# A change to a kernel

A Trainium2 kernel in raw Bass. Each change is traced through the code before it is run; then its result is given, and at the end why.

## The inputs

From the reference program:

~~~python
D_MODEL = 1024
BATCH = 1
SEQ = 512
DEPTH = 2
HEAD_DIM = 64
N_EVEN = (DEPTH + 1) // 2
N_ODD = DEPTH // 2
A_HEADS = D_MODEL // (4 * HEAD_DIM)
B_HEADS = D_MODEL // (2 * HEAD_DIM)
IDX_HEADS = 8
IDX_DIM = 64
TOPK_MAX = 256
C_HEADS = D_MODEL // HEAD_DIM
C_KV_HEADS = C_HEADS // 4
WINDOW = 128
FFN_HIDDEN = ((8 * D_MODEL // 3 + 255) // 256) * 256
Q_BLOCK = 128
NORM_EPS = 1e-6
EVEN_SIZES = (A_HEADS * 2 * HEAD_DIM,
              A_HEADS * 2 * HEAD_DIM,
              A_HEADS * 2 * HEAD_DIM,
              B_HEADS * HEAD_DIM,
              HEAD_DIM,
              HEAD_DIM,
              IDX_HEADS * IDX_DIM,
              IDX_DIM,
              IDX_HEADS)
EVEN_COLS = sum(EVEN_SIZES)
ODD_SIZES = (C_HEADS * HEAD_DIM, C_KV_HEADS * HEAD_DIM, C_KV_HEADS * HEAD_DIM)
ODD_COLS = sum(ODD_SIZES)
N_MIXERS = 2
N_A_LAYERS = (DEPTH + N_MIXERS - 1) // N_MIXERS
N_B_LAYERS = DEPTH // N_MIXERS
SSM_EXPAND = 2
D_INNER = SSM_EXPAND * D_MODEL
def setup_inputs(seed=0):
    out = dict(first_inputs(seed))
    for name, value in second_inputs(seed + 1).items():
        if name != "x":
            out[name + "_2"] = value
    return out
def setup_inputs(seed=0):
    import zlib
    import numpy as np
    out = dict(_drawn_inputs(seed))
    spreads = {}
    factors = {'norm_mix': 2.715,
     'norm_ffn': 4.725,
     'qn_a': 8.0,
     'kn_a': 8.0,
     'lam_q1': 5.867,
     'lam_k1': 8.0,
     'lam_q2': 5.776,
     'lam_k2': 8.0,
     'subln_a': 8.0,
     'qn_b': 8.0,
     'kn_b': 8.0,
     'qn_c': 8.0,
     'kn_c': 8.0,
     'sinks_c': 45.48,
     'cv_norm_2': 68.178,
     'cv_b_pw1_2': 162.968,
     'cv_dw_b_2': 200.0,
     'cv_ln_b_2': 114.229,
     'cv_b_pw2_2': 83.731,
     'ssm_norm_2': 5.618,
     'ssm_conv_b_2': 8.0,
     'ssm_d_2': 57.224,
     'ssm_gate_norm_2': 8.0,
     'cv_ln_g_2': 48.234,
     'ffn_norm_2': 6.909}
    for name, (base, spread) in spreads.items():
        noise = np.random.default_rng([zlib.crc32(name.encode()), seed]).standard_normal(out[name].shape)
        drawn = base * np.exp(spread * noise) if base else spread * noise
        out[name] = __import__('jax').numpy.asarray(drawn.astype(out[name].dtype))
    for name, factor in factors.items():
        out[name] = (out[name] * factor).astype(out[name].dtype)
    return out
~~~

## The kernel

This version passes the check below. Parts that the changes do not touch are left out, as marked.

~~~python
import math
from contextlib import ExitStack
import concourse.bass as bass
from concourse import mybir
ALU = mybir.AluOpType
ACT = mybir.ActivationFunctionType
AX_X = mybir.AxisListType.X
F32 = mybir.dt.float32
F32R = mybir.dt.float32r
P = 128
S = 512
NT = S // P
D = 1024
DC = D // P
HD = 64
F = 2816
FC = F // P
SLOT_W = 256
SLOT_K = 8
# ... lines 20 to 26 left out
TAPS = 31
PE_TAPS = [7, 7, 7, 7, 7, 9, 14, 15]
POOL_TAPS = [4, 4, 4, 4, 4, 4, 5, 5]
# ... lines 30 to 100 left out
def build(nc, t, out, sublayers=8):
    with ExitStack() as ctx:
# ... lines 103 to 115 left out
        h_hi = place("h_hi", [P, DC, S], F32R)
        h_lo = place("h_lo", [P, DC, S], F32R)
        w_raw = [place(f"w_raw{j}", [P, SLOT_K, SLOT_W]) for j in range(2)]
        w_hi = [place(f"w_hi{j}", [P, SLOT_K, SLOT_W], F32R) for j in range(2)]
        w_lo = [place(f"w_lo{j}", [P, SLOT_K, SLOT_W], F32R) for j in range(2)]
# ... lines 121 to 123 left out
        ident = place("ident", [P, P])
        ones = place("ones", [P, P])
# ... lines 126 to 128 left out
        after = place("after", [P, P])
        dist_off = base[0]
        dist = place("dist", [P, S])
# ... lines 132 to 144 left out
        tmp = [place(f"tmp{j}", [P, S]) for j in range(2)]
        sq = [place(f"sq{j}", [P, S]) for j in range(2)]
# ... lines 147 to 192 left out
        norm_col = place("norm_col", [P, NT])
# ... lines 194 to 232 left out
        bank = [ctx.enter_context(nc.psum_tensor(f"bank{j}", [P, S], F32)) for j in range(8)]
# ... lines 234 to 239 left out
        w_used = sem("w_used")
# ... lines 241 to 262 left out
        h_rounded = sem("h_rounded")
        h_ready = sem("h_ready")
# ... lines 265 to 280 left out
        y_ready = sem("y_ready")
# ... lines 282 to 288 left out
        yb_ready = sem("yb_ready")
# ... lines 290 to 350 left out
        o_ylow = sem("o_ylow")
        xg_rounded = sem("xg_rounded")
        xg_ready = sem("xg_ready")
# ... lines 354 to 401 left out
        SCAN_FILL = [20 * s for s in range(13)] + [256, 272, 280, 288, 296, 304]
        OUT_ORDER = [(0, 0), (1, 0), (0, 1), (1, 1), (2, 0), (2, 1), (3, 0), (3, 1)]
        OUT_LAST = [2, 3, 5, 7]
        def scan_parts(s):
            lo, hi = SCAN_FILL[s], SCAN_FILL[s + 1]
# ... lines 407 to 433 left out
        def col_range(name, j, n):
            r = ROWS[name] + j
            return cols[:, r:r + n]
# ... lines 437 to 443 left out
        H_BASE = {0: 0, 1: 8, 2: 16, 3: 24, 4: 32, 6: 40, "ln": 48, 8: 56}
        LATE = {5: 0, 7: 1}
# ... lines 446 to 466 left out
        def _(sp):
# ... lines 468 to 476 left out
            for j, name in enumerate(["qn_a", "kn_a", "qn_b", "kn_b", "qn_c", "kn_c"]):
                r = ROWS["qk_gain"] + j
                sp.dma_start(rows[r:r + 1, 0, :].rearrange("o (a d) -> o a d", a=2),
                             t[name].unsqueeze(1).to_broadcast([1, 2, HD])).then_inc(params_in, 16)
# ... lines 481 to 519 left out
            def load_swiglu(f):
# ... lines 521 to 530 left out
                with sp.Fori(0, 2) as i:
                    for j in range(6):
                        g, k0 = divmod(j, 3)
                        nk = 8 if k0 < 2 else FC - 16
# ... lines 535 to 657 left out
        def _(pool):
# ... lines 659 to 688 left out
            def odd_units():
# ... lines 690 to 697 left out
                def even_out(u):
# ... lines 699 to 702 left out
                    pool.tensor_tensor(p, p, pinv[:, e:e + 2].unsqueeze(2).to_broadcast([P, 2, w]), ALU.mult).then_inc(o_evened, 1)
# ... lines 704 to 708 left out
            def low_part(n, parity, nk, width):
                for m in range(2):
                    half = slice(width // 2 * m, width // 2 * m + width // 2)
                    pool.wait_ge(w_rounded, n * 2 + (m + 1))
                    pool.tensor_tensor(w_lo[parity][:, 0:nk, half], w_raw[parity][:, 0:nk, half],
                                       w_hi[parity][:, 0:nk, half].bitcast(F32), ALU.subtract).then_inc(w_split, 1)
            taps_in = [0]
            def pool_taps(c):
                tap = lambda k: cols[:, ROWS["dw_w"] + DC * k + c:ROWS["dw_w"] + DC * k + c + 1]
                acc = sq[c % 2]
                k0 = TAPS - POOL_TAPS[c]
# ... lines 720 to 724 left out
                pool.tensor_scalar(acc[:], u_pad[:, c, k0:k0 + S], tap(k0), None, ALU.mult).then_inc(own_tap_in, 1)
# ... lines 726 to 783 left out
        def ssm_pe(pe, take, freed, one_cm, slot_cm, h_chunk, follows):
# ... lines 785 to 800 left out
            def piece(d, f):
# ... lines 802 to 824 left out
                else:
                    hi, lo = w_hi[n % 2][:, f, P * m:P * m + P], w_lo[n % 2][:, f, P * m:P * m + P]
                    if kind == "out":
                        s_hi, s_lo, last = gh[:, f, :, :], gl[:, f, :, :], False
                    else:
                        s_hi, s_lo, last = h_hi[:, f, :], h_lo[:, f, :], f == SLOT_K - 1
# ... lines 831 to 833 left out
                if f == SLOT_K - 1:
                    ins.then_inc(w_used, 1)
                    if turned(d - 2):
                        turn(d - 2)
            def chunk_products(u):
                g, i = divmod(u, NT)
                tok = slice(P * i, P * i + P)
                pe.wait_ge(conv_silu, 6 * g + 6)
                take(7, cb_masked, u + 1)
                pe.matmul(bank[7][:, 0:P], b_cm[g % 2][:, tok], c_cm[g % 2][:, tok], start=True, stop=True).then_inc(cb_summed, 1)
# ... lines 844 to 916 left out
            for j, (m, k) in enumerate(OUT_ORDER):
# ... lines 918 to 922 left out
                slot_cm(n, n % 2, lambda c: gh[:, c, :, :], lambda c: gl[:, c, :, :], dst, k0=SLOT_K * k,
                        first=k == 0, last=k == 1)
            assert follows(5) == 5
        def odd_pe(pe, take, slot_cm, half_cm, slot_tok, h_chunk):
            n0, U = SLOT["odd"], O_UNITS
            def sums(j):
# ... lines 929 to 931 left out
                if j < KV_HEADS:
                    pe.matmul(bank[b][:], head_ones[:], sq[j % 2][:], start=True, stop=True).then_inc(o_summed, 1)
# ... lines 934 to 938 left out
            def query_part(f):
# ... lines 940 to 945 left out
                hi, lo = w_hi[n % 2][:, k, P * m:P * m + P], w_lo[n % 2][:, k, P * m:P * m + P]
# ... lines 947 to 949 left out
                if k == SLOT_K - 1:
                    ins.then_inc(w_used, 1)
            def scores(u):
                hp, i, w = o_tile(u)
                k0 = P * max(i - 1, 0)
# ... lines 955 to 958 left out
                for t_, b in enumerate(o_score_banks(u)):
                    lo = HD * t_
                    ins = pe.matmul(bank[b][:, 0:w], cq[lo:lo + HD, hp, P * i:P * i + P], ck[lo:lo + HD, hp // 2, k0:k0 + w],
                                    start=True, stop=True)
                ins.then_inc(o_scored, 1)
            def turn(u):
# ... lines 965 to 967 left out
                for q in range(2 * w // P):
                    ins = pe.transpose(bank[5][:, P * q:P * q + P], o_prob[u % 4][:, P * q:P * q + P], ident[:])
                ins.then_inc(o_turned, 1)
            def weigh(u):
                last, g, i, w = o_tail(u)
                if not last:
# ... lines 974 to 976 left out
                take(2, o_ylow, NT * g + i + 1)
# ... lines 978 to 982 left out
            slot_cm(n0, n0 % 2, lambda k: h_hi[:, k, :], lambda k: h_lo[:, k, :],
                    [take(O_BANK[j], o_normed, j + 1) for j in range(2)], before=h_chunk(2))
# ... lines 985 to 1013 left out
        def cv_pe(pe, take, freed, slot_cm, h_chunk, out_project, follows):
# ... lines 1015 to 1023 left out
            def mean_part(c):
# ... lines 1025 to 1027 left out
                ins = pe.matmul(bank[4][:], ones[:], v_cm[:, c, :], start=c == 0, stop=c == DC - 1)
                if c == DC - 1:
                    ins.then_inc(mean_summed, 1)
            for j in range(4):
                for q, by in enumerate((glu_done, sig_done)):
                    dst = [take(2 * q + m, by, 2 * j + m + 1) for m in range(2)]
                    slot_cm(n0 + 2 * j + q, (n0 + 2 * j + q) % 2, lambda k: h_hi[:, k, :], lambda k: h_lo[:, k, :], dst,
                            before=h_chunk(6) if j == 0 and q == 0 else None)
                    if 2 * j + q >= 2:
                        conv_taps(2 * j + q - 2)
                    if 2 * j + q >= 5:
                        mean_part(2 * j + q - 5)
            conv_taps(6)
            mean_part(3)
            conv_taps(7)
            for c in range(4, DC):
                mean_part(c)
            z0, r = SQ_BASE["ln"], ROOT_BASE["ln"]
            take(0, root_done, r + 1)
            for c in range(DC):
# ... lines 1048 to 1054 stand in the diff
            def take(b, by, count):
                if freed[b] is not None:
                    pe.wait_ge(*freed[b])
                freed[b] = (by, count)
                return bank[b]
            def slot_cm(n, parity, src_hi, src_lo, dst, nk=SLOT_K, k0=0, first=True, last=True, before=None, widths=(P, P)):
                def three(m, k):
                    hi, lo = w_hi[parity][:, k, P * m:P * m + P], w_lo[parity][:, k, P * m:P * m + P]
                    pe.matmul(dst[m][:], hi, src_hi(k0 + k), start=first and k == 0, stop=False)
                    pe.matmul(dst[m][:], hi, src_lo(k0 + k), start=False, stop=False)
                    ins = pe.matmul(dst[m][:], lo, src_hi(k0 + k), start=False, stop=last and k == nk - 1)
                    if k == nk - 1:
                        ins.then_inc(w_used, 1)
# ... lines 1068 to 1076 stand in the diff
                    for k in range(nk):
                        three(m, k)
            def half_cm(n, m, dst):
                pe.wait_ge(w_split, 2 * n + m + 1)
                for k in range(SLOT_K):
                    hi, lo = w_hi[n % 2][:, k, P * m:P * m + P], w_lo[n % 2][:, k, P * m:P * m + P]
                    pe.matmul(dst[:], hi, h_hi[:, k, :], start=k == 0, stop=False)
                    pe.matmul(dst[:], hi, h_lo[:, k, :], start=False, stop=False)
                    ins = pe.matmul(dst[:], lo, h_hi[:, k, :], start=False, stop=k == SLOT_K - 1)
                ins.then_inc(w_used, 1)
            def one_cm(n, dst, before=None, middle=None):
# ... lines 1088 to 1100 stand in the diff
                pe.wait_ge(w_split, 2 * n + 2)
# ... lines 1102 to 1108 stand in the diff
                        pe.matmul(dst[i], a_lo_, b_hi_, start=False, stop=False)
                        ins = pe.matmul(dst[i], a_hi_, b_lo_, start=False, stop=k == SLOT_K - 1)
                    if i % 2 == 1:
# ... lines 1112 to 1118 stand in the diff
                    pe.matmul(bank[4][:], ones[:], tmp[0][:], start=True, stop=False)
# ... lines 1120 to 1144 stand in the diff
                if g % 2 == 0 and half == 0:
                    take(7, ada_copied, g // 2 + 1)
                    if g >= 2:
                        pe.wait_ge(ada_added, g // 2)
                pe.wait_ge(ada_full[buf], 16 * (len(users) + 1))
                at = SLOT_W * (g % 2)
                for j in range(4):
                    ins = pe.matmul(bank[7][32 * j:32 * j + 32, at:at + SLOT_W],
                                    cond[:, 4 * half + j:4 * half + j + 1].to_broadcast([P, 32]), ada_w[buf][:, j, :],
                                    start=half == 0, stop=half == 1)
                ins.then_inc(ada_used, 1)
            def ada_columns(b):
                pe.wait_ge(ada_copied, b + 1)
# ... lines 1158 to 1167 left out
            pe.transpose(bank[5][:, 0:n], rows[0:n, 0, :], ident[0:n, 0:n]).then_inc(rows_t, 1)
            freed[5] = (cols_ready, 1)
            for c in range(DC):
                take(c % 4, x_ready, c + 1)
                for i in range(NT):
                    ins = pe.transpose(bank[c % 4][:, P * i:P * i + P], x_tok[:, i, P * c:P * c + P], ident[:])
# ... lines 1174 to 1183 left out
            def later_rows():
                pe.wait_ge(params_later, 16 * N_LATER_LOADS)
                take(5, cols_ready, NSTACK)
                for s in range(1, NSTACK):
                    n = STACK_ROWS[s]
                    ins = pe.transpose(bank[5][:, P * (s - 1):P * (s - 1) + n], rows[0:n, s, :], ident[0:n, 0:n])
# ... lines 1190 to 1192 left out
                pe.matmul(bank[6][:, 0:1], ones[0:1, :], lam_val[:], start=True, stop=True).then_inc(lam_s, 1)
            def project(parts, nh, base_slot, qk_sq0, qk_root0, qk0, plain0, after_slot=None, mid_slot=None):
# ... lines 1195 to 1197 left out
                def head_sums():
# ... lines 1199 to 1201 left out
                    if 1 <= r - qk_root0 <= 8:
                        for i in range(NT):
                            ins = pe.matmul(bank[4][:, 2 * i:2 * i + 2], sq[z % 2][:, P * i:P * i + P], head_ones[:, 0:P:HD],
# ... lines 1205 to 1207 left out
                    pe.matmul(bank[4][:], head_ones[:], sq[z % 2][:], start=True, stop=True).then_inc(sq_summed, 1)
                for s, part in enumerate(parts):
                    n = base_slot + s
                    banks = (chunk % 4, (chunk + 1) % 4)
                    before = h_chunk(nh) if s == 0 else None
# ... lines 1213 to 1218 left out
                    elif part[0] == "tok":
# ... lines 1220 to 1224 left out
                        slot_tok(n, dst, width, before, lambda: mid_slot(s))
# ... lines 1226 to 1260 left out
            def out_project(base_slot, x_base, src_hi, src_lo, kslots=1, before=None, then_norm=None):
                for m in range(4):
# ... lines 1263 to 1266 left out
                    for k in range(kslots):
                        n = base_slot + kslots * m + k
                        slot_cm(n, n % 2, src_hi, src_lo, dst, k0=SLOT_K * k, first=k == 0, last=k == kslots - 1,
                                before=before if m == 0 else None)
# ... lines 1271 to 1273 left out
            def swiglu(f, nh, then_norm):
# ... lines 1275 to 1294 left out
                def down_step(i, waits):
                    for g in range(2):
# ... lines 1297 to 1301 left out
                        for k0 in range(3):
                            j = 3 * g + k0
                            if m == 0:
                                pe.wait_ge(a_ready, m0 + min(8 * k0 + 8, FC) + AHEAD)
                            slot_cm(i * 6 + (n0 + j), (n0 + j) % 2, lambda k: a_hi[:, k, :], lambda k: a_lo[:, k, :],
                                    [bank[2 * g], bank[2 * g + 1]], nk=8 if k0 < 2 else FC - 16, k0=8 * k0,
                                    first=k0 == 0, last=k0 == 2)
# ... lines 1309 to 1314 left out
            def attention():
                pe.wait_ge(qk_normed, 13)
                pe.wait_ge(plain_copied, 11)
                def scores(n):
# ... lines 1319 to 1323 left out
                    for t_ in range(2):
                        lo = HD * t_
                        ins = pe.matmul(bank[b + t_][:, 0:w], a[lo:lo + HD, q, P * i:P * i + P], k_[lo:lo + HD, 0:w],
                                        start=True, stop=True)
                    ins.then_inc(s_summed, 1)
                def turn(n):
# ... lines 1330 to 1332 left out
                    if diff:
                        take(4, pt_copied, n + 1)
                        for j in range(i + 1):
                            ins = pe.transpose(bank[4][:, P * j:P * j + P], src[:, 0, P * j:P * j + P], ident[:])
                    else:
                        places = dsa_turn_banks(i)
                        for b in sorted({b for b, _ in places}):
                            take(b, pt_copied, n + 1)
                        for t_, (b, at) in enumerate(places):
                            for j in range(i + 1):
                                ins = pe.transpose(bank[b][:, at + P * j:at + P * j + P], src[:, t_, P * j:P * j + P], ident[:])
                    ins.then_inc(p_turned, 1)
                def diff_values(n):
                    _, i, h, w = att_unit(n)
# ... lines 1347 to 1354 left out
                def dsa_values(d):
                    i = DSA_TILES[d]
                    pe.wait_ge(pt_copied, N_DIFF + 4 * d + 4)
                    take(6, y_ready, d + 1)
# ... lines 1359 to 1363 left out
                def tile_back(k):
                    pe.wait_ge(yb_scaled, k + 1)
                    take(5, yb_ready, k + 1)
                    for c in range(4):
                        ins = pe.transpose(bank[5][:, P * c:P * c + P], y_raw[k][:, P * c:P * c + P], ident[:])
# ... lines 1369 to 1386 left out
            def index_scores(v):
# ... lines 1388 to 1391 left out
                lo = HD * (h % 2)
                pe.matmul(bank[b][:, 0:w], iq[lo:lo + HD, h // 2, P * i:P * i + P], ik[lo:lo + HD, 0:w],
                          start=True, stop=True).then_inc(idx_summed, 1)
            def after_even(s):
                ada_block(ADA_FIRST + s)
                if s == 2:
                    later_rows()
                if 4 <= s < 10:
                    pe.wait_ge(plain_copied, 7)
                    for v in range(4 * (s - 4), 4 * (s - 4) + 4):
                        index_scores(v)
            EVEN_PARTS = [("qk", "plain"), ("bv",), ("plain", "plain"), ("plain", "plain"), ("q", "q"), ("q", "q"),
                          ("q", "q"), ("q", "q"), ("qk", "qk"), ("qk", "qk"), ("tok", 256), ("tok", 256)]
            project(EVEN_PARTS, 0, 0, SQ_BASE["even"], ROOT_BASE["even"], 0, 0, after_even,
                    lambda s: ada_columns(ADA_FIRST + s - 1))
            attention()
# ... lines 1408 to 1420 stand in the diff
                ssm_pe(pe, take, freed, one_cm, slot_cm, h_chunk, follows)
            if n_sub > 5:
                swiglu(2, 5, follows(6))
            if n_sub > 6:
                cv_pe(pe, take, freed, slot_cm, h_chunk, out_project, follows)
            if n_sub > 7:
                swiglu(3, 7, 8)
            for c in range(DC):
                pe.wait_ge(h_scaled, h_made() + c + 1)
                take(c % 4, out_copied, c + 1)
                for i in range(NT):
                    ins = pe.transpose(bank[c % 4][:, P * i:P * i + P], stage[c % 4][:, P * i:P * i + P], ident[:])
                ins.then_inc(out_t, 1)
        def ssm_act(act, round_half):
# ... lines 1435 to 1437 left out
            act.wait_ge(w_used, 2 * n0 + 2)
# ... lines 1439 to 1445 left out
            def conv_act(d):
# ... lines 1447 to 1451 left out
                dst = tmp[d % 2] if kind == "x" else b_cm[g % 2] if kind == "b" else c_cm[g % 2]
                act.activation(dst[:], tmp[d % 2][:], ACT.Silu).then_inc(conv_silu, 1)
# ... lines 1454 to 1460 left out
            def gate_silu(d):
                kind, g, r, c = dense(d)
                j, m = divmod(r, 2)
                act.wait_ge(w_used, 2 * (n0 + 1 + d // 2) + m + 1)
# ... lines 1465 to 1521 left out
        def odd_act(act, round_half):
            n0, U = SLOT["odd"], O_UNITS
            def square(j):
                n, m = o_slot(j)
                act.wait_ge(w_used, 2 * n + m + 1)
                if j >= 2:
                    act.wait_ge(o_summed, j - 1)
                act.activation(sq[j % 2][:], bank[O_BANK[j]][:], ACT.Square).then_inc(o_squared, 1)
# ... lines 1530 to 1562 left out
            def round_y(u):
                last, g, i, w = o_tail(u)
# ... lines 1565 to 1575 left out
            for m in range(2):
                act.wait_ge(w_used, 2 * (n0 + 2) + m + 1)
# ... lines 1578 to 1602 left out
        def _(act):
# ... lines 1604 to 1613 left out
            def round_half(n, m):
# ... lines 1615 to 1618 left out
                nk = slot_rows(n)
                if m == 0:
                    act.wait_ge(w_full[n % 2], 16 * (loads_upto[n] + parts_of.get(n, 1)))
                if n >= 2:
                    whole = n - 2 in tok_slots or n in widths
                    act.wait_ge(w_used, 2 * (n - 2) + (2 if whole else m + 1))
                act.activation(w_hi[n % 2][:, 0:nk, half], w_raw[n % 2][:, 0:nk, half], ACT.Copy).then_inc(w_rounded, 1)
            def norm_squares(nn, c0=0, c1=DC):
                for c in range(c0, c1):
# ... lines 1628 to 1630 left out
                    act.activation(sq[c % 2][:] if c else tmp[0][:], x_cm[:, c, :], ACT.Square).then_inc(x_squared, 1)
            def gained(nn, c0, c1):
# ... lines 1633 to 1635 left out
                for c in range(c0, c1):
                    act.activation(h_hi[:, c, :], x_cm[:, c, :], ACT.Copy, scale=col(name, at + c)).then_inc(xg_rounded, 1)
# ... lines 1638 to 1656 left out
            def norm(nn):
# ... lines 1658 to 1661 left out
                for c in range(DC):
                    act.wait_ge(h_scaled, H_BASE[nn] + c + 1)
                    shift = mod[:, SHIFT_COL[nn] + c:SHIFT_COL[nn] + c + 1] if nn < 4 else 0.0
                    act.activation(h_hi[:, c, :], stage[c % 4][:], ACT.Identity, bias=shift).then_inc(h_rounded, 1)
            def project(parts, base_slot, sq0, root0, qk0, dests, after_slot=None, mid_slot=None):
# ... lines 1667 to 1679 left out
                for s, part in enumerate(parts):
                    n = base_slot + s
                    if part[0] in ("tok", "bv"):
                        for m in range(2):
                            act.wait_ge(w_used, 2 * n + m + 1)
# ... lines 1685 to 1694 left out
                    for m in range(2):
                        b = (2 * s + m) % 4
                        act.wait_ge(w_used, 2 * n + m + 1)
                        if part[m] in ("q", "qk"):
# ... lines 1699 to 1701 left out
                            act.activation(sq[z % 2][:], bank[b][:], ACT.Square).then_inc(sq_ready, 1)
# ... lines 1703 to 1719 left out
            def attention():
# ... lines 1721 to 1746 left out
                def square_y(k):
# ... lines 1748 to 1750 left out
                    act.activation(tmp[0][:], bank[5 + k % 2][:], ACT.Square).then_inc(y_squares, 1)
# ... lines 1752 to 1779 left out
            def swiglu(f, nn, then_norm):
                m0, n0 = FC * f, SLOT[f"gu{f}"]
                def round_in_loop(i, j, m):
# ... lines 1783 to 1786 left out
                    act.wait_ge(w_used, i * 4 + (2 * (n0 + j) + m + 1))
                    act.activation(w_hi[par][:, :, half], w_raw[par][:, :, half], ACT.Copy).then_inc(w_rounded, 1)
                with act.Fori(0, FC // 2) as i:
                    for q in range(2):
                        act.wait_ge(w_used, i * 4 + (2 * n0 + q + 1))
                        if nn in LATE:
                            act.wait_ge(g_scaled, i * 2 + (FC * LATE[nn] + q + 1))
                            act.activation(sq[q][:], sq[q][:], ACT.Silu).then_inc(silu_done, 1)
                        else:
                            act.wait_ge(gated, i * 2 + (m0 + q + AHEAD))
                            act.activation(sq[q][:], bank[q][:], ACT.Silu).then_inc(silu_done, 1)
# ... lines 1798 to 1816 left out
            act.activation(cond[:], col_range("c", 0, DC), ACT.Silu).then_inc(cond_ready, 1)
# ... lines 1818 to 1861 left out
            act.wait_ge(w_used, 2 * N_EVEN)
            attention()
            follows = lambda k: k if n_sub > k else 8
# ... lines 1865 to 1882 left out
            if n_sub > 6:
# ... lines 1884 to 1891 left out
                for c in range(DC):
                    if c % 2 == 0:
                        round_slots(SLOT["cv"] + c, 1)
                    act.wait_ge(w_used, 2 * (SLOT["cv"] + 2 * (c // 2) + 1) + c % 2 + 1)
# ... lines 1896 to 1906 left out
                for c in range(DC):
                    act.wait_ge(centred, c + 1)
                    act.wait_ge(sq_summed, z0 + c - 1)
                    act.activation(sq[(z0 + c) % 2][:], v_cm[:, c, :], ACT.Square).then_inc(sq_ready, 1)
                rms("ln", (sq_summed, z0 + DC), D, 1e-5)
                for c in range(DC):
                    act.wait_ge(h_scaled, H_BASE["ln"] + c + 1)
# ... lines 1914 to 1916 left out
                    act.activation(ln_hi[:, c, :], stage[c % 4][:], ACT.Copy).then_inc(h_rounded, 1)
# ... lines 1918 to 1922 left out
        def ssm_dve(dve, link):
# ... lines 1924 to 1939 left out
            def convolve(d):
                kind, g, r, c = dense(d)
                src_, acc = bank[d % 3], tmp[d % 2]
                dve.wait_ge(w_used, 2 * (n0 + 1) + d + 1)
# ... lines 1944 to 1965 left out
            def weights(u):
                for q in range(2):
# ... lines 1968 to 1970 left out
                    dve.tensor_tensor(e, e, cb_mask[u % 2][:].unsqueeze(1).to_broadcast([P, 4, P]), ALU.mult).then_inc(mix_ready, 1)
# ... lines 1972 to 2039 left out
        def cv_dve(dve, link):
# ... lines 2041 to 2043 left out
            def own_taps(c):
                v = v_cm[:, c, :]
                tap = lambda k: cols[:, ROWS["dw_w"] + DC * k + c:ROWS["dw_w"] + DC * k + c + 1]
                k0 = PE_TAPS[c]
# ... lines 2048 to 2057 left out
            def glu_pair(j):
                for c in (2 * j, 2 * j + 1):
                    dve.wait_ge(sig_done, c + 1)
                    dve.scalar_tensor_tensor(out=u_pad[:, c, pad:pad + S], in0=bank[c % 2][:], scalar=col("cv_b_pw1", c),
                                             in1=tmp[c % 2][:], op0=ALU.add, op1=ALU.mult).then_inc(glu_done, 1)
# ... lines 2063 to 2074 left out
        def odd_dve(dve, link):
# ... lines 2076 to 2120 left out
            def low_y(u):
                last, g, i, w = o_tail(u)
# ... lines 2123 to 2126 left out
                dve.tensor_tensor(oy_lo[:, hd, P * i:P * i + P], bank[2][:, 0:2 * P].rearrange("p (h q) -> p h q", q=P),
                                  oy_hi[:, hd, P * i:P * i + P].bitcast(F32), ALU.subtract).then_inc(o_ylow, 1)
# ... lines 2129 to 2142 left out
        def _(dve):
# ... lines 2144 to 2148 left out
            def rinv_recip(nn):
                dve.wait_ge(root_done, ROOT_BASE[f"n{nn}"] + 1)
                dve.reciprocal(norm_col[:], norm_col[:]).then_inc(rinv_ready, 1)
# ... lines 2152 to 2162 left out
            def norm_scale(ri, scale_chunk, low_chunk):
                for c in range(DC + 2):
                    if c < DC:
                        if c >= 4:
                            dve.wait_ge(h_ready, LOW[0] + c - 3)
                        scale_chunk(c, stage[c % 4], ri).then_inc(h_scaled, 1)
                    if c >= 2:
                        dve.wait_ge(h_rounded, LOW[0] + c - 1)
                        low_chunk(c - 2, stage[(c - 2) % 4]).then_inc(h_ready, 1)
# ... lines 2172 to 2177 left out
            def norm(nn):
# ... lines 2179 to 2182 left out
                def low_chunk(c, src):
                    if nn < 4:
                        return dve.scalar_tensor_tensor(
                            out=h_lo[:, c, :], in0=src[:], scalar=mod[:, SHIFT_COL[nn] + c:SHIFT_COL[nn] + c + 1],
                            in1=h_hi[:, c, :].bitcast(F32), op0=ALU.add, op1=ALU.subtract)
                    return dve.tensor_tensor(h_lo[:, c, :], src[:], h_hi[:, c, :].bitcast(F32), ALU.subtract)
# ... lines 2189 to 2204 left out
            def ada_add(b):
                dve.wait_ge(ada_col, b + 1)
                dve.tensor_tensor(mod[:, 4 * b:4 * b + 4], bank[7][:, 0:4], col_range("ada_b", 4 * b, 4), ALU.add
# ... lines 2208 to 2214 left out
            def add_squares(nn, c0, c1):
                for c in range(max(c0, 1), min(c1, DC - 1)):
                    dve.wait_ge(x_squared, DC * nn + c + 1)
                    if c >= 2:
                        dve.wait_ge(x_sq_added, 6 * nn + c - 1)
                    dve.tensor_tensor(tmp[0][:], tmp[0][:], sq[c % 2][:], ALU.add).then_inc(x_sq_added, 1)
            def gained_low(nn, c0, c1):
                name, at = NORM_GAIN[nn]
                for c in range(c0, c1):
                    dve.wait_ge(xg_rounded, DC * LATE[nn] + c + 1)
                    dve.scalar_tensor_tensor(out=h_lo[:, c, :], in0=x_cm[:, c, :], scalar=col(name, at + c),
                                             in1=h_hi[:, c, :].bitcast(F32), op0=ALU.mult, op1=ALU.subtract).then_inc(xg_ready, 1)
            def x_add(x0, gates, then_norm, bias=False, last_slots=lambda m: 0):
                for m in range(4):
                    if m >= 1:
                        add_squares(then_norm, 2 * m - 2, 2 * m)
                    for q in range(2):
                        c = 2 * m + q
# ... lines 2233 to 2241 stand in the diff
                    ri = rinv(f"n{nn}")
                    l0 = FC * LATE[nn]
                def gate_up(i):
                    if nn in LATE:
                        for q in range(2):
                            dve.wait_ge(w_used, i * 4 + (2 * n0 + q + 1))
                            dve.wait_ge(gated, i * 2 + (m0 + q + AHEAD - 1))
                            dve.tensor_tensor(sq[q][:], bank[q][:], ri[:], ALU.mult).then_inc(g_scaled, 1)
                        for q in range(2):
                            dve.wait_ge(silu_done, i * 2 + (m0 + q + 1))
                            dve.tensor_tensor(sq[q][:], sq[q][:], ri[:], ALU.mult).then_inc(s_scaled, 1)
                    for q in range(2):
                        dve.wait_ge(w_used, i * 4 + (2 * n0 + 2 + q + 1))
                        if nn in LATE:
# ... lines 2256 to 2259 left out
                        dve.tensor_tensor(tmp[q][:], sq[q][:], bank[2 + q][:], ALU.mult).then_inc(gated, 1)
                    for q in range(2):
                        dve.wait_ge(a_rounded, i * 2 + (m0 + q + 1))
                        hi = a_hi[:, bass.ds(i * 2 + q, 1), :].bitcast(F32)
                        dve.tensor_tensor(a_lo[:, bass.ds(i * 2 + q, 1), :], tmp[q][:].unsqueeze(1), hi, ALU.subtract
                                          ).then_inc(a_ready, 1)
                with dve.Fori(0, FC // 2) as i:
                    gate_up(i)
                n0 = SLOT[f"down{f}"]
                then_norm = 2 * f + 2
                for m in range(4):
                    if m >= 1:
                        add_squares(then_norm, 2 * m - 2, 2 * m)
                    for q in range(2):
                        c = 2 * m + q
                        dve.wait_ge(w_used, 2 * (n0 + 3 * m + 2) + q + 1)
                        if gate is None:
                            dve.tensor_tensor(x_cm[:, c, :], bank[c % 4][:], x_cm[:, c, :], ALU.add).then_inc(x_ready, 1)
# ... lines 2278 to 2284 stand in the diff
            dve.wait_ge(rows_t, 1)
            dve.tensor_copy(cols[:, 0:n], bank[5][:, 0:n]).then_inc(cols_ready, 1)
            dve.wait_ge(cols_ready, 1)
            dve.wait_ge(cond_ready, 1)
            add_squares(0, 1, DC - 1)
            for b in range(ADA_FIRST):
                if b == 2:
                    rinv_recip(0)
                ada_copy(b)
                ada_add(b)
            for j in range(6):
                ins = dve.tensor_scalar(qk_gain[:, j:j + 1], col("qk_gain", j), -(HD ** -0.5) if j % 2 == 0 else 1.0, None,
# ... lines 2297 to 2317 left out
            def make_gain(nn, scale0, name, j):
                return dve.scalar_tensor_tensor(out=gain[:, nn, :], in0=mod[:, scale0:scale0 + 8], scalar=1.0,
                                                in1=col_range(name, j, 8), op0=ALU.add, op1=ALU.mult)
# ... lines 2321 to 2323 left out
            dve.wait_ge(h_ready, DC)
            link(dve.tensor_scalar(tmp[0][:, 0:P], dist[:, S - P:S], BIG / 10, SCORE_MASKED, ALU.is_ge, ALU.mult))
# ... lines 2326 to 2338 left out
            def take_top(i, r0, r1):
                w = P * (i + 1)
                sc = score[:, i - 1, 0:w]
                if r0 == 0:
                    dve.wait_ge(idx_added, I_HEADS * i)
                    diag = score[:, i - 1, P * i:w]
                    link(dve.tensor_tensor(diag, diag, tmp[0][:, 0:P], ALU.add))
                for _ in range(r0, r1):
                    link(dve.max(top8[:], sc))
                    link(dve.match_replace(sc, top8[:], sc, SCORE_TAKEN))
                if r1 == TOPK // 8:
                    link(dve.tensor_scalar(sc, sc, (SCORE_MASKED + SCORE_TAKEN) / 2 - 1e37, BIG, ALU.is_gt, ALU.mult))
                    link(dve.tensor_tensor(dist_sel[:, i - 1, 0:w], sc, dist[:, S - w:S], ALU.add))
# ... lines 2352 to 2396 left out
            def attention():
# ... lines 2398 to 2431 left out
                def back_low(k):
                    dve.wait_ge(yb_rounded, k + 1)
                    hd = h_hi[:, 0:4, P * k:P * k + P].bitcast(F32)
                    dve.scalar_tensor_tensor(out=h_lo[:, 0:4, P * k:P * k + P], in0=bank[5][:].rearrange("p (c q) -> p c q", q=P),
                                             scalar=subln_col[:], in1=hd, op0=ALU.mult, op1=ALU.subtract).then_inc(yb_ready, 1)
                def dsa_low(d):
                    i = DSA_TILES[d]
                    dve.wait_ge(y_rounded, d + 1)
                    dve.tensor_tensor(h_lo[:, 4:8, P * i:P * i + P], bank[6][:].rearrange("p (c q) -> p c q", q=P),
                                      h_hi[:, 4:8, P * i:P * i + P].bitcast(F32), ALU.subtract).then_inc(y_ready, 1)
# ... lines 2442 to 2475 left out
            if n_sub > 4:
                norm(4)
                ssm_dve(dve, link)
                for m in range(4):
                    if m >= 1:
                        add_squares(5, 2 * m - 2, 2 * m)
                    for q in range(2):
                        c = 2 * m + q
                        dve.wait_ge(w_used, 2 * (SLOT["ssm_out"] + OUT_LAST[m]) + q + 1)
# ... lines 2485 to 2492 left out
                norm_scale(rinv("ln"), lambda c, dst, ri: dve.tensor_tensor(dst[:], v_cm[:, c, :], ri[:], ALU.mult),
                           lambda c, src: dve.tensor_tensor(ln_lo[:, c, :], src[:], ln_hi[:, c, :].bitcast(F32), ALU.subtract))
# ... lines 2495 to 2518 left out
~~~

## The check

Each version is built for the chip and then run in the instruction-level simulator with its race detector on. The run must end, and the outputs must be finite and agree with the reference within bounds. A version can fail by a data race, a semaphore race, a deadlock, NaN or inf, wrong values, a read of memory that it has not written, or a refusal by the build. The simulator fills memory that was never written with NaN and refuses most reads of bytes that still belong to an earlier tile.

## Change 1, to the kernel above

~~~diff
--- before.py
+++ after.py
@@ -1048,7 +1048,7 @@
                 pe.wait_ge(sq_ready, z0 + c + 1)
                 pe.matmul(bank[0][:], ones[:], sq[(z0 + c) % 2][:], start=c == 0, stop=c == DC - 1).then_inc(sq_summed, 1)
             out_project(SLOT["pw2"], 56, lambda k: ln_hi[:, k, :], lambda k: ln_lo[:, k, :],
-                        before=lambda k: pe.wait_ge(h_ready, H_BASE["ln"] + k + 1), then_norm=follows(7))
+                        before=lambda k, low: pe.wait_ge(h_ready if low else h_rounded, H_BASE["ln"] + k + 1), then_norm=follows(7))
         @block.tensor
         def _(pe):
             freed = [None] * 8
@@ -1068,9 +1068,17 @@
                 if before is not None:
                     pe.wait_ge(w_split, n * 2 + 2)
                     for k in range(nk):
-                        before(k)
+                        before(k, False)
                         for m in range(2):
-                            three(m, k)
+                            for w in (w_hi, w_lo):
+                                pe.matmul(dst[m][:], w[parity][:, k, P * m:P * m + P], src_hi(k0 + k),
+                                          start=first and k == 0 and w is w_hi, stop=False)
+                        before(k, True)
+                        for m in range(2):
+                            ins = pe.matmul(dst[m][:], w_hi[parity][:, k, P * m:P * m + P], src_lo(k0 + k), start=False,
+                                            stop=last and k == nk - 1)
+                            if k == nk - 1:
+                                ins.then_inc(w_used, 1)
                     return
                 for m in range(2):
                     pe.wait_ge(w_split, n * 2 + (m + 1))
@@ -1088,13 +1096,15 @@
                 pe.wait_ge(w_split, 2 * n + 2)
                 for k in range(SLOT_K):
                     if before is not None:
-                        before(k)
+                        before(k, False)
                     if middle is not None and k == SLOT_K // 2:
                         middle()
                     hi, lo = w_hi[n % 2][:, k, 0:P], w_lo[n % 2][:, k, 0:P]
                     pe.matmul(dst[:], hi, h_hi[:, k, :], start=k == 0, stop=False)
-                    pe.matmul(dst[:], hi, h_lo[:, k, :], start=False, stop=False)
-                    ins = pe.matmul(dst[:], lo, h_hi[:, k, :], start=False, stop=k == SLOT_K - 1)
+                    pe.matmul(dst[:], lo, h_hi[:, k, :], start=False, stop=False)
+                    if before is not None:
+                        before(k, True)
+                    ins = pe.matmul(dst[:], hi, h_lo[:, k, :], start=False, stop=k == SLOT_K - 1)
                 ins.then_inc(w_used, 2)
             def slot_tok(n, dst, width, before=None, middle=None):
                 parity = n % 2
@@ -1102,7 +1112,7 @@
                 for i in range(NT):
                     for k in range(SLOT_K):
                         if before is not None and i == 0:
-                            before(k)
+                            before(k, True)
                         a_hi_, a_lo_ = h_hi[:, k, P * i:P * i + P], h_lo[:, k, P * i:P * i + P]
                         b_hi_, b_lo_ = w_hi[parity][:, k, 0:width], w_lo[parity][:, k, 0:width]
                         pe.matmul(dst[i], a_hi_, b_hi_, start=k == 0, stop=False)
@@ -1112,7 +1122,14 @@
                         ins.then_inc(w_used, 1)
                     if i == 1 and middle is not None:
                         middle()
+            def stay_busy(n):
+                if freed[5] is not None:
+                    pe.wait_ge(*freed[5])
+                for _ in range(n):
+                    pe.matmul(bank[5][:, 0:TAPS * DC], ones[:], col_range("dw_w", 0, TAPS * DC), start=True, stop=True)
             def norm_sums(nn):
+                if 0 < nn < 8 and nn not in LATE:
+                    stay_busy(2)
                 take(4, root_done, ROOT_BASE[f"n{nn}"] + 1)
                 pe.wait_ge(x_sq_added, 6 * nn + 6)
                 if nn in LATE:
@@ -1120,25 +1137,28 @@
                     pe.wait_ge(x_squared, DC * nn + DC)
                     pe.matmul(bank[4][:], ones[:], sq[1][:], start=False, stop=True).then_inc(x_sq_summed, 1)
                     return
+                for i in range(NT):
+                    pe.matmul(bank[4][:, i:i + 1], tmp[0][:, P * i:P * i + P], ones[:, 0:1], start=i == 0, stop=False)
                 pe.wait_ge(x_squared, DC * nn + DC)
                 for i in range(NT):
-                    tok = slice(P * i, P * i + P)
-                    pe.matmul(bank[4][:, i:i + 1], tmp[0][:, tok], ones[:, 0:1], start=True, stop=False)
-                    ins = pe.matmul(bank[4][:, i:i + 1], sq[1][:, tok], ones[:, 0:1], start=False, stop=True)
+                    ins = pe.matmul(bank[4][:, i:i + 1], sq[1][:, P * i:P * i + P], ones[:, 0:1], start=False, stop=i == NT - 1)
                 ins.then_inc(x_sq_summed, 1)
             def spread(nn):
+                if 0 < nn < 8:
+                    stay_busy(1)
                 pe.wait_ge(rinv_ready, ROOT_BASE[f"n{nn}"] + 1)
                 take(4, h_scaled, H_BASE[nn] + DC)
                 for i in range(NT):
-                    ins = pe.matmul(bank[4][:, P * i:P * i + P], norm_col[:, i:i + 1].to_broadcast([P, P]), ident[:],
-                                    start=True, stop=True)
+                    ins = pe.transpose(bank[4][:, P * i:P * i + P], norm_col[:, i:i + 1].to_broadcast([P, P]), ident[:])
                 ins.then_inc(rinv_spread, 1)
+                if 0 < nn < 8:
+                    stay_busy(4)
             def h_chunk(nh):
-                def wait(k):
+                def wait(k, low):
                     if nh in LATE:
-                        pe.wait_ge(xg_ready, DC * LATE[nh] + k + 1)
+                        pe.wait_ge(xg_ready if low else xg_rounded, DC * LATE[nh] + k + 1)
                     else:
-                        pe.wait_ge(h_ready, H_BASE[nh] + k + 1)
+                        pe.wait_ge(h_ready if low else h_rounded, H_BASE[nh] + k + 1)
                 return wait
             def ada_rows(g, half):
                 buf, users = ada_half(g, half)
@@ -1408,13 +1428,13 @@
             freed[7] = (ada_added, ADA_BLOCKS)
             follows = lambda k: k if n_sub > k else 8
             out_project(SLOT["out0"], 8, lambda k: h_hi[:, k, :], lambda k: h_lo[:, k, :],
-                        before=lambda k: pe.wait_ge(yb_ready if k < 4 else y_ready, 4), then_norm=follows(1))
+                        before=lambda k, low: pe.wait_ge(yb_ready if k < 4 else y_ready, 4), then_norm=follows(1))
             if n_sub > 1:
                 swiglu(0, 1, follows(2))
             if n_sub > 2:
                 odd_pe(pe, take, slot_cm, half_cm, slot_tok, h_chunk)
                 out_project(SLOT["out1"], 24, lambda k: oy_hi[:, k, :], lambda k: oy_lo[:, k, :],
-                            before=lambda k: pe.wait_ge(o_ylow, NT * (k // 2) + NT), then_norm=follows(3))
+                            before=lambda k, low: pe.wait_ge(o_ylow, NT * (k // 2) + NT), then_norm=follows(3))
             if n_sub > 3:
                 swiglu(1, 3, follows(4))
             if n_sub > 4:
@@ -2233,9 +2253,10 @@
                         dve.wait_ge(w_used, 2 * last_slots(m) + q + 1)
                         dve.scalar_tensor_tensor(out=x_cm[:, c, :], in0=bank[c % 4][:], scalar=gates(c), in1=x_cm[:, c, :],
                                                  op0=ALU.add if bias else ALU.mult, op1=ALU.add).then_inc(x_ready, 1)
+                        if c == DC - 2:
+                            add_squares(then_norm, c, c + 1)
                     if then_norm in LATE:
                         gained_low(then_norm, 2 * m, 2 * m + 2)
-                add_squares(then_norm, 6, 8)
             def swiglu(f, gate, nn=None):
                 m0, n0 = FC * f, SLOT[f"gu{f}"]
                 if nn in LATE:
@@ -2278,7 +2299,8 @@
                         else:
                             dve.scalar_tensor_tensor(out=x_cm[:, c, :], in0=bank[c % 4][:], scalar=mod[:, gate + c:gate + c + 1],
                                                      in1=x_cm[:, c, :], op0=ALU.mult, op1=ALU.add).then_inc(x_ready, 1)
-                add_squares(then_norm, 6, 8)
+                        if c == DC - 2:
+                            add_squares(then_norm, c, c + 1)
             dve.memset(eps_col[1e-6][:], 1e-6).then_inc(gated, AHEAD)
             dve.memset(eps_col[1e-5][:], 1e-5).then_inc(a_ready, AHEAD)
             n = STACK_ROWS[0]
~~~

### Trace

1. The hunks in order.
   - pw2's `before` takes `(k, low)` and picks `h_rounded` or `h_ready`.
   - `slot_cm` with `before` runs two products on `src_hi`, then waits, then runs one on `src_lo`, for two banks.
   - `one_cm` gets the same reordering.
   - `slot_tok` calls `before(k, True)`.
   - A new `stay_busy(n)` writes `bank[5][:, 0:248]` from `ones` and `cols`.
   - `norm_sums` calls it for some norms and splits its loop over `tmp[0]` and `sq[1]`, with one start for bank 4.
   - `spread` uses `pe.transpose` and calls `stay_busy`; `h_chunk` gains `low`.
   - The lambdas of out0 and out1 take `low`.
   - `add_squares` for chunk 6 moves ahead of chunk 7, in `x_add` and in the down step of `swiglu`.

2. Does `h_rounded` count as `h_ready` does? ScalarE's `norm` writes `h_hi[:, c, :]` and does `.then_inc(h_rounded, 1)`, once per chunk, after waiting `h_scaled` at `H_BASE[nn] + c + 1`. The ln loop does the same into `ln_hi`. The DVE waits `h_rounded` at `LOW[0] + c - 1` before its `low_chunk(c - 2)`, so one base serves both semaphores.
   For nn=1, chunk 0 waits for 9, chunk 3 for 12, chunk 7 for 16; for ln, 49 to 56. The one engine increments in order, so each value means that chunk is written. For norms 5 and 7, `gained` writes `h_hi` and increments `xg_rounded`, and `gained_low` waits at `DC * LATE[nn] + c + 1`, the number `wait(k, low)` uses. The high half is covered.

3. Can a matmul read `h_lo` too early? In `slot_cm`, k=0: `before(0, False)`, four matmuls on `src_hi`, `before(0, True)`, then `src_lo`. The second wait is on `h_ready`, or `xg_ready`, incremented by the DVE write of the low part. `one_cm` places its low matmul after `before(k, True)`; `slot_tok` waits only on the low semaphore, which follows the high one because the DVE waits on rounding first. For out0 and out1 the lambdas ignore `low` and keep waits that cover both halves.

4. Accumulation and `w_used` in `slot_cm`: with first true, k=0, the `w_hi` matmul starts each bank and `w_lo` adds. At k=7 the low matmul stops and increments once for each m, two per slot as before. Its source and weights have all been consumed by that point in PE order, and the Trainium skill's TensorE page says matmuls complete in program order. `one_cm` still adds 2.

5. Bank 4 in `norm_sums`: only i=0 has `start`. Do columns 1, 2 and 3 add onto old data? The Trainium skill's PSUM page says a first matmul clears the bits of the whole 2 KiB bank in the quadrants written, and a later matmul overwrites where the bit is clear. The output has 128 partitions, so all four quadrants clear at i=0; columns 1 to 3 overwrite. The second loop, with `sq[1]`, finds the bits set and adds. The old version's four starts are thus replaced with equal sums.
   The first loop follows `pe.wait_ge(x_sq_added, 6 * nn + 6)`, the last addition into `tmp[0]`; the second follows the wait for `x_squared` at 8 per norm, which covers chunk 7 in `sq[1]`. Closed.

6. `spread`: the former matmul gave out[p, q] = norm_col[q, i]. `transpose` is in.T @ identity, with in[k, p] = norm_col[k, i] for every p, hence the same value. Both are F32 and the output is F32 PSUM, 128 columns; the four pieces fill 512 columns, one bank. `rinv_ready` still precedes the read of `norm_col`, and `take(4, ...)` still precedes the write. The broadcast operand was already a PE operand there.

7. `stay_busy`: who writes its operands? 31 * 8 = 248 columns of `cols`, exactly the range that `tap` addresses (8 * 30 + 7 = 247). It is filled from bank 5. `later_rows` does `take(5, cols_ready, NSTACK)`, so the next taker of bank 5 waits for all stacks. `tile_back` takes bank 5 in `attention`, before norm 1, the first norm to satisfy `0 < nn`. Hence the read follows the writes, and no NaN enters. The result is never read.

8. Does `stay_busy` hit a reader of bank 5? It waits `freed[5]` without changing it. After attention this is `(yb_ready, 4)`: `back_low` reads bank 5 after waiting on ScalarE's `yb_rounded`, so both readers are over. Later takers wait on the same entry, and PE writes among themselves stay in order. The bank 5 takes of the odd and ssm sublayers are left out (among them those in lines 844 to 916 and 965 to 967); the printed discipline hands `take` or `freed` to each of them. 248 fp32 columns are 992 bytes, inside the bank.

9. Can its wait hang? `freed[5]` names a reader of an earlier PE product, needing no later PE instruction. At norm 1 `yb_ready` 4 was already required by out0. The following `stay_busy(4)` in `spread` adds no new semaphore. Nothing cyclic appears.

10. `add_squares(then_norm, c, c + 1)` with c=6 runs range(6, 7); the old call with (6, 8) also ran only 6, as the bound is `DC - 1` = 7. Counts remain six per norm. The DVE now waits `x_squared` at 8 * nn + 7 before adding chunk 7 to x. Does ScalarE's square of chunk 6 need chunk 7? `norm_squares` goes chunk by chunk, using `sq[0]` for 6; its waits (1628 to 1630) are left out. Chunk 6's `x_ready` is already posted and `x_sq_added` for 4 and 5 was done at m=3's start. The printed order supplies no cycle. The out loop of ssm keeps its own call.

11. Other printed callers of `before`: odd passes `h_chunk(2)`, cv `h_chunk(6)`, both through `slot_cm`; `project` builds it from `h_chunk`. The two-argument form agrees at every printed call.

12. Forecast: no printed line gives a fault. The riskiest new access is the `stay_busy` write to bank 5, closed by `pe.wait_ge(*freed[5])`; the one-start bank 4 sums rest on the bank-wide clear. The remaining doubt is in omitted bank 5 users and ScalarE waits. A pass is expected.

Verdict before the run: it passes the check (chance of passing: 84 in 100).

### Result

The version passed the check. It also gave the right result on a Trainium2 chip.

## Why change 1 passed

A near version read memory that it had not written, or went out of bounds:

~~~text
RuntimeError: Attempt to read data for sbuf tensor dist_63 (id: 20) accessed memory that's potentially conflicting with
  - y_carried_186 (line 113, 
~~~

From that version to this one:

~~~diff
--- before.py
+++ after.py
@@ -1127,5 +1127,5 @@
                     pe.wait_ge(*freed[5])
                 for _ in range(n):
-                    pe.matmul(bank[5][:, 0:2 * P], ones[:], dist[:, 0:2 * P], start=True, stop=True)
+                    pe.matmul(bank[5][:, 0:TAPS * DC], ones[:], col_range("dw_w", 0, TAPS * DC), start=True, stop=True)
             def norm_sums(nn):
                 if 0 < nn < 8 and nn not in LATE:
~~~

The change could most easily have broken in `stay_busy`, whose matmul result nobody uses but whose operands still have to be live. It reads `col_range("dw_w", 0, TAPS * DC)`, 31 * 8 = 248 columns of `cols`. `cols` is filled from bank 5 under `cols_ready`, and the tap lambdas read the same columns in the convolution sublayer, so these bytes must stay valid at least until then. `stay_busy` is guarded by `0 < nn < 8`, `norm_sums` skips it for the norms in `LATE` (5 and 7), and `H_BASE` has no entry for 5 or 7, so `spread` does not run for them; its last call is for norm 6, before those taps. The placement of `cols` is left out, but the taps still need the same bytes after the last call.

The near version differs only in reading `dist[:, 0:2 * P]`. Its message says a read of `dist_63` touched memory "potentially conflicting with" `y_carried_186`. The message names no instruction; the reader is the `stay_busy` matmul, since only that line differs and the version without its read of `dist` passes. The line `dist_off = base[0]` just before `dist` is placed fits a later tensor laid over it; the placement of `y_carried` is not printed.

The deciding rule, from the check and the message: a matmul's read of bytes that another tile now owns is refused, even if the product is discarded.

The write side holds through `pe.wait_ge(*freed[5])`. The bank 4 sums hold because the start at `i == 0` clears the whole bank's bits, by the PSUM page.

The trace in hindsight. The forecast was right. Step 7 came nearest: it found who fills the `dw_w` columns and that the fill precedes the reads, but never asked whether a later tensor takes over those bytes, which is what the near version failed on. Step 5 is right: by the PSUM page a later matmul adds where the bit is set and overwrites where it is clear, and columns 1 to 3 are clear after the first matmul. Step 8 rests partly on left-out users of bank 5, and step 10 on left-out ScalarE waits. The simulator and chip runs settle these doubts for this kernel as run.

To carry over. When filler work is added that reads an existing tensor, check that the tensor still owns its bytes at every call, including the latest one, and not only that it was written before the first read.
